# A change to a kernel

A Trainium2 kernel in raw Bass. Each change is traced through the code before it is run; then its result is given, and at the end why.

## The inputs

From the reference program:

~~~python
D_MODEL = 1024
BATCH = 1
SEQ = 512
DEPTH = 1
GRID_W = 64
N_MEM = 256
HEAD_DIM = 64
NA_HEADS = 6
NA_WIDTH = NA_HEADS * HEAD_DIM
NA_WIN_ROWS = 8
NA_WIN_COLS = 16
RW_HEADS = 6
RW_WIDTH = RW_HEADS * HEAD_DIM
DECAY_LORA = 64
AAA_LORA = 64
GATE_LORA = 128
MEM_HEADS = 4
MEM_WIDTH = MEM_HEADS * HEAD_DIM
N_BRANCH = 3
N_EXPERTS = 16
EC_CAPACITY = 2
EXPERT_FF = 2 * D_MODEL
RMS_EPS = 1e-6
GN_EPS = 64e-5
IN_WIDTHS = (NA_WIDTH, NA_WIDTH, NA_WIDTH, RW_WIDTH, RW_WIDTH, RW_WIDTH, DECAY_LORA, AAA_LORA, GATE_LORA, MEM_WIDTH, D_MODEL, D_MODEL, D_MODEL)
D_IN = sum(IN_WIDTHS)
CHUNK = 64
MIX_A_WIDTH = D_MODEL // 2
MIX_B_WIDTH = D_MODEL - MIX_A_WIDTH
A_GROUPS = 8
A_GROUP_DIM = MIX_A_WIDTH // A_GROUPS
A_BLOCK = 128
B_HEADS = 8
B_HEAD_DIM = MIX_B_WIDTH // B_HEADS
B_LEFT_CHUNKS = 8
B_BAND = (B_LEFT_CHUNKS + 1) * CHUNK
REL_CLIP = 128
PEER_HEADS = 8
PEER_NKEYS = 128
PEER_EXPERTS = PEER_NKEYS * PEER_NKEYS
PEER_QDIM = 256
PEER_HALF = PEER_QDIM // 2
EPS = 1e-6
def setup_inputs(seed=0):
    out = dict(first_inputs(seed))
    for name, value in second_inputs(seed + 1).items():
        if name != "x":
            out[name + "_2"] = value
    return out
def setup_inputs(seed=0):
    import zlib
    import numpy as np
    out = dict(_drawn_inputs(seed))
    spreads = {}
    factors = {'norm_mix_g': 3.11,
     'norm_mem_g': 8.0,
     'na_rpb': 5.493,
     'rw_mu_w': 7.635,
     'rw_w2': 2.843,
     'rw_a0': 3.193,
     'rw_k_k': 27.675,
     'rw_k_a': 4.714,
     'rw_ln_g': 23.326,
     'rw_ln_b': 18.137,
     'norm_ffn_g': 3.375,
     'ln_mix_g_2': 3.97,
     'gmlp_norm_g_2': 20.282,
     'q_norm_g_2': 8.0,
     'k_norm_g_2': 8.0,
     'rel_bias_2': 24.149,
     'ln_ffn_g_2': 64.0,
     'gmlp_b_s_2': 3.545}
    for name, (base, spread) in spreads.items():
        noise = np.random.default_rng([zlib.crc32(name.encode()), seed]).standard_normal(out[name].shape)
        drawn = base * np.exp(spread * noise) if base else spread * noise
        out[name] = jnp.asarray(drawn.astype(out[name].dtype))
    for name, factor in factors.items():
        out[name] = (out[name] * factor).astype(out[name].dtype)
    return out
~~~

## The kernel

This version passes the check below. Parts that the changes do not touch are left out, as marked.

~~~python
import itertools
import math
import numpy as np
import concourse.bass as bass
from concourse import mybir
F32, F32R, I32, U32 = mybir.dt.float32, mybir.dt.float32r, mybir.dt.int32, mybir.dt.uint32
ACT, ALU, AX = mybir.ActivationFunctionType, mybir.AluOpType, mybir.AxisListType
ADD, SUB, MUL, MAX = ALU.add, ALU.subtract, ALU.mult, ALU.max
C_IDENT, C_ONES, C_M4, C_LVL, C_EYE, C_HEADS, C_SPREAD, C_SCAN, C_BD, C_IOTA, C_WM, C_EM, C_ES, C_END = (
    0, 128, 256, 512, 896, 960, 992, 1280, 1792, 1920, 2432, 2560, 2688, 2696)
(K_MIX, K_MEM, K_FFN, K_MIX2, K_FFN2, K_MU, K_MUWA, K_W0, K_A0, K_KK, K_KA, K_RK, K_LNG, K_LNB, K_QN, K_KN, K_END) = (
    0, 8, 16, 24, 32, 40, 58, 60, 66, 72, 75, 78, 81, 84, 87, 88, 89)
# ... lines 13 to 32 left out
    def wait_ge(self, *names):
        for name in names:
            if name in self.c.point:
                self.at_least(*self.c.point[name])
            else:
                assert not self.c.strict, name
# ... lines 39 to 50 left out
    def mark(self, name):
        self.c.set(name, self.sem, self.n)
# ... lines 53 to 62 left out
class Tensor(Engine):
# ... lines 64 to 71 left out
    def split(self, out, pairs, name, st=True, sp=True):
        for k, (l, r) in enumerate(pairs):
            end = k == len(pairs) - 1
            self.mm(out, l[0], r[0], st and k == 0, False)
            self.mm(out, l[0], r[1], False, False)
            self.mm(out, l[1], r[0], False, sp and end, name if end else None)
class Lanes(Engine):
    def tt(self, o, a, b, op, name=None, free=False):
        free or self.own()
        self.done(self.e.tensor_tensor(o, a, b, op), name)
# ... lines 82 to 87 left out
    def stt(self, o, a, sc, b, o0, o1, name=None, free=False):
        free or self.own()
        self.done(self.e.scalar_tensor_tensor(out=o, in0=a, scalar=sc, in1=b, op0=o0, op1=o1), name)
    def cp(self, o, a, name=None, free=False):
        free or self.own()
        self.done(self.e.tensor_copy(o, a), name)
# ... lines 94 to 102 left out
    def ttr(self, o, a, b, scale, start, o0, o1, acc, name=None, free=False):
        free or self.own()
        self.done(self.e.tensor_tensor_reduce(out=o, in0=a, in1=b, scale=scale, scalar=start, op0=o0, op1=o1, accum_out=acc), name)
# ... lines 106 to 118 left out
    def act(self, o, a, f, name=None, **k):
        self.own()
        self.done(self.e.activation(o, a, f, **k), name)
# ... lines 122 to 124 left out
    def next(self, tag="", skip=0):
        self.n += skip
        n, k = self.n, len(self.ids)
        self.n += 1
        before = [(self.name, n - k)] if n >= k else list(self.first)
        return self.ids[n % k], (self.name, n), before
# ... lines 131 to 134 left out
def block_program(nc, I, O):
# ... lines 136 to 148 left out
    PS = [nc.alloc_psum_tensor(f"ps{i}", [128, 512], F32)[:, :] for i in range(8)]
# ... lines 150 to 157 left out
    def col(k, n=1):
        return cols[:, k:k + n]
    def row3(ap, n):
        return ap.rearrange("p (a b) -> p a b", a=1).to_broadcast([128, n, ap.shape[-1]])
    def w8(slot):
        return slot.rearrange("p (k c) -> p k c", k=8)
# ... lines 164 to 168 left out
    HB = [(L(f"wa_hi{i}", 12288 + 2048 * i, 8, 128, dt=F32R), L(f"wa_lo{i}", 13312 + 2048 * i, 8, 128, dt=F32R)) for i in range(2)]
    XNa, JKa = A("xn_a", 8192, 4, 1024), A("jk_a", 12288, 1024)
    pr, pk, pv = (A(n, 1542 * i, 3, 514) for i, n in enumerate(("p_r", "p_k", "p_v")))
# ... lines 172 to 175 left out
    T1, T3, T4, T5, T2 = (A(n, T1o + 1536 * i, 3, 512) for i, n in enumerate(("rw_t1", "rw_t3", "rw_t4", "rw_t5", "rw_t2")))
# ... lines 177 to 181 left out
    Tm, TT, X1 = (A(n, T1o + 1536 + 384 * i, 6, 64) for i, n in enumerate(("inv_t", "inv_tt", "inv_x")))
# ... lines 183 to 191 left out
    def chunk_of(n):
        return w8(ring[n // 2 % NS])[:, :, 128 * (n % 2):128 * (n % 2) + 128]
    def dv_chunk(dv, n):
        hi, lo = HB[n % 2]
# ... lines 196 to 201 left out
        else:
            dv.cp(hi, w)
        dv.tt(lo, w, hi.bitcast(F32), SUB, name=("wlo", n))
    def chunk_pairs(n):
        hi, lo = HB[n % 2]
        return [((hi[:, k, :], lo[:, k, :]), (h2[0][:, k, :], h2[1][:, k, :])) for k in range(8)]
    def pe_start(pe):
# ... lines 209 to 213 left out
        for k, pair_ in enumerate(chunk_pairs(0)):
            pe.wait_ge(("wlo", 0), ("hlo", k))
            pe.split(PS[0], [pair_], ("proj", 0), k == 0, k == 7)
        for n in range(1, 11):
# ... lines 218 to 220 left out
            pe.split(PS[n % 8], chunk_pairs(n), ("proj", n))
    def dv_start(dv):
# ... lines 223 to 230 left out
        dv.recip(sc, sc, name="inv_a")
# ... lines 232 to 234 left out
        for c in range(8):
            dv.wait_ge(("hhi", c))
            dv.stt(h2[1][:, c, :], PS[c], col(K_MIX + c), h2[0][:, c, :].bitcast(F32), MUL, SUB, name=("hlo", c))
        for n in range(11):
            dv_chunk(dv, n + 1)
    def ac_start(ac):
# ... lines 241 to 248 left out
        ac.act(sc, sc, ACT.Sqrt, name="std_a")
        ac.wait_ge("inv_a", ("x", 3))
        ac.act(XNa[:, 3, :], X[:, 3, :], ACT.Copy, scale=sc[:, 3:4], name=("xn_a", 3))
        ac.wait_ge("cols")
        for c in range(8):
            ac.wait_ge(("tr_h", c))
            ac.act(h2[0][:, c, :], PS[c], ACT.Copy, scale=col(K_MIX + c), name=("hhi", c))
            if c == 4:
                ac.wait_ge(("tile", 0))
                ac.act(HB[1][0], chunk_of(1), ACT.Copy, name="whi_1")
        for n in range(11):
            ac.wait_ge(("proj", n))
            ac.act(dst11[n], PS[n % 8], ACT.Copy, name=("evict_in", n))
# ... lines 262 to 278 left out
    def pe_filler(pe):
        turn = Turn("fill", FB, [("evict_in", 10)])
        for m in range(35):
# ... lines 282 to 285 left out
            for k in range(8):
                pe.split(PS[b], pairs[k:k + 1], ("proj", n) if k == 7 else None, k == 0, k == 7)
# ... lines 288 to 296 left out
        for _ in range(MEM_LAG):
# ... lines 298 to 315 left out
    def dv_filler(dv):
# ... lines 317 to 334 left out
        for _ in range(MEM_LAG - 2):
            yield
        turn = Turn("fill", FB)
        turn.n = 38
        for c in range(8):
            b, use, _ = turn.next()
            if c % 2:
                dv.wait_ge(("mem_tr", c))
                dv.ts(mT[:, c, :], PS[b][:, 0:256], col(K_MEM + c), MUL, name=use)
                dv.mark(("mem_t", c))
            yield
    def ac_filler(ac):
        turn = Turn("fill", FB)
        free = [None, None]
        for m in range(35):
# ... lines 350 to 359 left out
            else:
                ac.act(SB[q], PS[b], ACT.Copy, scale=0.125 if m < 3 or m >= 9 else 1.0, name=use)
            if 6 <= m < 9:
# ... lines 363 to 370 left out
                ac.act(SB[q], PS[b], ACT.Copy, name=use)
# ... lines 372 to 380 left out
        ac.act(sc, sc, ACT.Sqrt, name="mem_std")
        for _ in range(MEM_LAG - 1):
            yield
        for c in range(8):
            b, use, _ = turn.next()
            if c % 2 == 0:
                ac.wait_ge(("mem_tr", c), "mem_n")
                ac.act(mT[:, c, :], PS[b][:, 0:256], ACT.Copy, scale=col(K_MEM + c), name=use)
                ac.mark(("mem_t", c))
            yield
        for half in range(2):
            for a in range(2):
# ... lines 393 to 396 left out
                ac.act((mk, mv)[half][:, a, :], PS[b][:, 0:256], ACT.Copy, name=use)
# ... lines 398 to 425 left out
    def steps_of(d, prep, matrix, chunks, fill):
        for n in prep(d):
            fill(n)
        before = iter(())
        for j in range(4):
            for n, _ in enumerate(matrix(d, j)):
# ... lines 432 to 438 left out
        for _ in before:
# ... lines 440 to 453 left out
        b, use, before = turn.next()
# ... lines 455 to 471 left out
    def ac_prep(ac, turn, d):
# ... lines 473 to 477 left out
        for c in range(3):
            b, use, _ = turn.next()
            ac.wait_ge(("w_ps", d, c))
            ac.act(T3[:, c, :], PS[b], ACT.Sigmoid, bias=col(K_W0 + 3 * d + c), name=use)
            b, use, _ = turn.next()
            ac.wait_ge(("a_ps", d, c))
            ac.act(T2[:, c, :], PS[b], ACT.Sigmoid, bias=col(K_A0 + 3 * d + c), name=use)
        ac.mark(("sig", d))
        yield PREP[2]
        b, use, _ = turn.next()
# ... lines 488 to 494 left out
        ac.act(T5, T5, ACT.Exp, name=("e0", d))
        ac.act(T3, T4, ACT.Exp, scale=-1.0, name=("e1", d))
        ac.act(T4, T4, ACT.Exp, name=("e2", d))
# ... lines 498 to 502 left out
    def dv_prep(dv, turn, d):
        dv.signals(f"dve_rw{d}")
        fw = slice(None, None, None) if d == 0 else slice(None, None, -1)
        lo = 0 if d == 0 else 2
        def delta(out, p):
            dv.tt(out, p[:, :, lo:lo + 512], p[:, :, 1:513], SUB)
# ... lines 509 to 512 left out
        dv.tt(T5[:, 0, :], pw[:, lo:lo + 512], pw[:, 1:513], SUB)
        dv.stt(T5[:, 1, fw], T5[:, 0, :], col(K_MUWA + d), pw[:, 1:513], MUL, ADD, name=("mix_w", d))
        yield PREP[0]
        delta(T1, pk)
        for c in range(3):
            dv.stt(K[:, c, fw], T1[:, c, :], col(K_MU + (d * 3 + 1) * 3 + c), pk[:, c, 1:513], MUL, ADD, name=("k_mix", d))
        yield PREP[1]
        turn.next(skip=5)
        for c in range(3):
            dv.ts(T1[:, c, :], K[:, c, :], col(K_KK + c), MUL, name=("kk", d))
        dv.wait_ge(("a_ps", d, 2), ("w_ps", d, 2))
        dv.tt(T5, T1, T1, MUL, name=("kk_sq", d))
# ... lines 525 to 528 left out
        for c in range(3):
            dv.stt(R[:, c, fw], P2[:, c, :], col(K_MU + d * 9 + c), pr[:, c, 1:513], MUL, ADD, name=("r_mix", d))
# ... lines 531 to 538 left out
        dv.tt(T5, T4, T3, SUB, name=("e0_in", d))
# ... lines 540 to 557 left out
        for c in range(3):
            dv.stt(AR[:, c, :, 0:128], T1[:, c, :].rearrange("p (j t) -> p j t", j=4), -1.0,
# ... lines 560 to 569 left out
        dv.cp(PC, T4[:, :, 63:512:64], name=("prep", d))
    def po_prep(po, d):
        lo = 0 if d == 0 else 2
        fw = slice(None, None, None) if d == 0 else slice(None, None, -1)
# ... lines 574 to 577 left out
        po.tt(P1, pv[:, :, lo:lo + 512], pv[:, :, 1:513], SUB)
        for c in range(3):
            po.ts(P1[:, c, :], P1[:, c, :], col(K_MU + (d * 3 + 2) * 3 + c), MUL)
# ... lines 581 to 585 left out
        for c in range(3):
            po.ts(P1[:, c, :], T2[:, c, :], 1.0, SUB, col(K_KA + c), MUL)
        po.ts(P1, P1, 1.0, ADD)
        po.tt(K, K, P1, MUL, name=("k_new", d))
# ... lines 590 to 592 left out
        for c in range(3):
            po.ts(P1[:, c, :], P1[:, c, :], col(K_RK + c), MUL, name=("rkr", d))
        yield PREP[4]
        po.wait_ge(("kk_n", d))
        po.tt(T2, T2, T1, MUL, name=("b_vec", d))
# ... lines 598 to 600 left out
    HG = [slice(3 * g, 3 * g + 3) for g in range(2)]
    HALF = [slice(64 * q, 64 * q + 64) for q in range(2)]
# ... lines 603 to 612 left out
    def pe_matrix(pe, turn, d, j):
        jt = slice(128 * j, 128 * j + 128)
        M4, ATok, At, U0 = bufs(j)
        for hs in M4H:
# ... lines 617 to 621 left out
            for i, c in enumerate(hs):
                for m, src in enumerate((T2, K)):
                    lo = 256 * i + 128 * m
                    for e in range(2):
                        for q in range(2):
                            pe.mm(PS[banks[e]][HALF[q], lo:lo + 128], src[HALF[e], c, 128 * j + 64 * q:128 * j + 64 * q + 64],
# ... lines 628 to 630 left out
        for n, src in enumerate((None, T2, K, VV)):
# ... lines 632 to 641 left out
        for g in range(2):
# ... lines 643 to 648 left out
            for n in range(3):
                nc_ = slice(64 * n, 64 * n + 64)
# ... lines 651 to 676 left out
        b, use, before = turn.next()
# ... lines 678 to 695 left out
        b, use, before = turn.next()
# ... lines 697 to 702 left out
    def ac_matrix(ac, turn, d, j):
# ... lines 704 to 707 left out
        for n in range(4):
            b, use, _ = turn.next()
            ac.wait_ge(("tok_ps", d, j, n), *last_chunk(d, j))
            ac.act(ATok[:, n, :], PS[b][:, 0:384], ACT.Copy, name=use)
            ac.mark(("tok", d, j, n))
        yield
        def t_out(n, g):
            ac.wait_ge(("t_ps", d, j, n, g))
            ac.act(Tm[:, HG[g], :], heads(PS[TB[g]][:, 0:192]), ACT.Copy, name=("t", d, j, n, g))
# ... lines 717 to 720 left out
        for n in range(1, 6):
            for g in range(2):
                b, use, _ = turn.next()
                ac.wait_ge(("x_ps", d, j, n, g))
                ac.act(X1[:, HG[g], :], heads(PS[b][:, 0:192]), ACT.Copy, name=use)
# ... lines 726 to 732 left out
        b, use, _ = turn.next()
# ... lines 734 to 736 left out
        ac.act(MV, PS[b][:, 0:384], ACT.Copy, name=use)
        ac.mark(("mv", d, j))
        yield
        for q in range(2):
            b, use, _ = turn.next()
            ac.wait_ge(("dec_ps", d, j, q))
            ac.act(At[:, :, HALF[q]], heads(PS[b][:, 0:192]), ACT.Copy, name=use)
            ac.mark(("at", d, j, q))
        yield
        b, use, _ = turn.next()
        ac.wait_ge(("u0_ps", d, j))
        ac.act(U0, PS[b][:, 0:384], ACT.Copy, name=use)
# ... lines 749 to 752 left out
    def dv_matrix(dv, turn, d, j):
# ... lines 754 to 763 left out
        for _ in range(4):
            turn.next()
        yield
        for g, q in enumerate(HG):
# ... lines 768 to 771 left out
        for g, q in enumerate(HG):
            b, use, _ = turn.next()
            dv.wait_ge(("t_ps", d, j, 0, g))
            dv.cp(TT[:, q, :], heads(PS[b][:, 0:192]), name=use)
            dv.mark(("tt", d, j, 0, g))
            yield
        for n in range(1, 6):
# ... lines 779 to 781 left out
            for g, q in enumerate(HG):
# ... lines 783 to 793 left out
    def po_matrix(po, d, j):
# ... lines 795 to 797 left out
        for n in range(1, 6):
# ... lines 799 to 801 left out
            level(po, BT[n], slice(0, 6), n, M4, name=("masked", d, j, n))
        for i in range(26):
            yield
    def pe_chunks(pe, turn, d, j):
        M4, ATok, At, U0 = bufs(j)
        for q in range(2):
# ... lines 808 to 822 left out
            for p in range(3):
                pc = slice(64 * p, 64 * p + 64)
                for e in range(2):
                    hc = slice(64 * (2 * p + e), 64 * (2 * p + e) + 64)
                    pe.mm(PS[b][HALF[e], pc], ATok[r, 1, hc], U[r, hc], True, False)
                for e in range(2):
                    hc = slice(64 * (2 * p + e), 64 * (2 * p + e) + 64)
# ... lines 830 to 837 left out
            for p in range(3):
                oc = slice(64 * p, 64 * p + 64)
# ... lines 840 to 848 left out
    def dv_chunks(dv, turn, d, j):
# ... lines 850 to 852 left out
        for q in range(2):
# ... lines 854 to 870 left out
            if d == 0:
                o = yS[:, :, 64 * n:64 * n + 64]
                dv.cp(o, heads(PS[b0][:, 0:192]), name=use0)
# ... lines 874 to 888 left out
        for _ in range(6):
            yield
    mx = A("mem_x", 0, 2, 1024)
    def sp_rw(sp):
        fill = Filler(sp_filler(sp))
        def prep(d):
# ... lines 895 to 899 left out
            yield from PREP
# ... lines 901 to 916 left out
        turn = Turn("pb", PB, [("evict_in", 10), ("hlo", 7)])
# ... lines 918 to 923 left out
        turn = Turn("pb", PB)
# ... lines 925 to 930 left out
        turn = Turn("pb", PB)
# ... lines 932 to 939 left out
    def halve(dv, src, hi, lo, name=None):
        dv.cp(hi, src)
        dv.tt(lo, src, hi.bitcast(F32), SUB, name=name)
# ... lines 943 to 949 left out
    def kv_operands(half, a, k):
        w = w8(ring[(MEM_T + half) % NS])
        q = slice(128 * a, 128 * a + 128)
# ... lines 953 to 998 left out
        ps, use, before = out_bank(("var",))
# ... lines 1000 to 1015 left out
    def dv_out(dv):
        def mean(c):
            ps, use, _ = out_bank(("mean", c))
            dv.wait_ge(("mean_ps", c))
            dv.stt(yS[:, c, :], ps, -1.0 / 64, yS[:, c, :], MUL, ADD, name=use)
            dv.tt(N3[:, c, :], yS[:, c, :], yS[:, c, :], MUL, name=("sqd", c))
        def spread(c):
# ... lines 1023 to 1025 left out
            dv.ts(yS[:, c, :], yS[:, c, :], col(K_LNG + c), MUL, col(K_LNB + c), ADD)
# ... lines 1027 to 1037 left out
        ps, use, _ = out_bank(("var",))
# ... lines 1039 to 1059 left out
        ac.act(N5, lg, ACT.Sigmoid, name="sig_g")
# ... lines 1061 to 1068 left out
        st, tt = mid_turns()
# ... lines 1070 to 1104 left out
        st, tt = mid_turns()
# ... lines 1106 to 1136 left out
    def ac_mid(ac):
        ac.signals("act_mid")
        st, tt = mid_turns()
        between = ac_out(ac)
        for u in range(23):
            next(between, None)
            if u < 20:
                g, hp, i = UNITS1[u]
                n = QKV[g][3]
                for e in range(2):
# ... lines 1147 to 1150 left out
                    if g == "na":
                        ac.act(P, P, ACT.Exp, bias=m, scale=-1.0, accum_out=l, name=("mid_e", u, e))
# ... lines 1153 to 1157 left out
            if 2 <= u < 22:
# ... lines 1159 to 1162 left out
                for e in range(2):
# ... lines 1164 to 1167 left out
                    ac.act(prob_set((g, hp))[e][:, 0:n, 128 * i:128 * i + 128], PS[b][:, 0:128 * n].rearrange("p (a b) -> p a b", a=n),
                           ACT.Copy, name=use)
# ... lines 1170 to 1184 left out
    def ac_btile(ac, m, tile, taken, n0=0):
        hi, lo = HB2[m % 2]
        ac.wait_ge(("tile", tile))
        ac.wait_ge((taken, m - 2) if m >= 2 else ("mid_o_ps", "na", 1 + m))
        ac.act(hi, w8(ring[tile % NS]), ACT.Copy, name=(taken, "hi", m))
    def dv_btile(dv, m, tile, taken):
        hi, lo = HB2[m % 2]
        dv.wait_ge((taken, "hi", m))
        dv.tt(lo, w8(ring[tile % NS]), hi.bitcast(F32), SUB, name=(taken, "lo", m))
    mg = A("merged", 13824, 8, 512)
    sgs = [A(f"gates{i}", o, 6, 512) for i, o in enumerate((4608, 7680, 0, 10752))]
# ... lines 1196 to 1198 left out
    def sp_merge(sp):
# ... lines 1200 to 1202 left out
        sp_tile(sp, 28, [("br", "lo", 0)])
# ... lines 1204 to 1212 left out
        for t in range(4, 8):
            sp_tile(sp, 25 + t, [("br", "lo", t - 3)])
        sp.wait_ge(("mgd", 3))
        sp.dma(rt, I["rt"].rearrange("p (a b) -> p a b", a=8), "router", "router")
    def pe_merge(pe):
        pe.signals("pe_out")
        turn = Turn("out", list(range(8)), MID_END)
        for f2 in range(4):
            hi, lo = HB2[f2 % 2]
            for a in range(2):
                for br in range(3):
                    b, use, before = turn.next()
                    q = slice(128 * a, 128 * a + 128)
                    pe.wait_ge(("br", "lo", f2), "yh", ("ob", 14), *before)
                    pe.split(PS[b], [((hi[:, k, q], lo[:, k, q]), (YH[:, k, :], YL[:, k, :])) for k in range(KC[br][0], sum(KC[br]))],
                             ("br_ps", f2, a, br))
            pe.mark(("br", f2))
        turn = Turn("wo", list(range(7)), [("out", 23)])
        for n in range(4):
            m = 4 + n
            hi, lo = HB2[m % 2]
            for i in range(4):
                b, use, before = turn.next()
                q = slice(128 * i, 128 * i + 128)
                pe.wait_ge(("br", "lo", m), "mg_lo", *before)
                pe.split(PS[b][:, 0:256], [((YH[:, k, q], YL[:, k, q]), (hi[:, k, :], lo[:, k, :])) for k in range(8)], ("wo_ps", n, i))
# ... lines 1239 to 1259 left out
    def dv_merge(dv):
        dv.signals("dve_out")
        turn = Turn("out", list(range(8)))
# ... lines 1263 to 1276 left out
        dv.cp(YH[:, 0:4, :], mg[:, 0:4, :])
        dv.tt(YL[:, 0:4, :], mg[:, 0:4, :], YH[:, 0:4, :].bitcast(F32), SUB)
        dv.wait_ge("mg_hi")
        dv.tt(YL[:, 4:8, :], mg[:, 4:8, :], YH[:, 4:8, :].bitcast(F32), SUB, name="mg_lo")
        dv_btile(dv, 5, 30, "br")
        turn = Turn("wo", list(range(7)))
# ... lines 1283 to 1302 left out
    def ac_norm(ac, i, junk, sq, col0=0, of=None):
# ... lines 1304 to 1307 left out
        ac.act(q, q, ACT.Sqrt, name=(sq, "std", i))
# ... lines 1309 to 1316 left out
    def ac_merge(ac):
# ... lines 1318 to 1322 left out
        ac.act(YH[:, 4:8, :], mg[:, 4:8, :], ACT.Copy, name="mg_hi")
# ... lines 1324 to 1354 left out
    def sp_moe(sp):
        for n, src in enumerate(expert_tiles()):
# ... lines 1357 to 1359 left out
            elif s < 8:
                sp.wait_ge(("wo_ps", 3, 3), ("br", "lo", 7))
            elif s < 11:
                sp.wait_ge(("br", "lo", s - 3))
# ... lines 1364 to 1376 left out
    def pe_moe(pe):
# ... lines 1378 to 1395 left out
        for c in range(8):
            for fh in range(2):
                for bk, busy in ((GBK, "silu"), (UBK, "gated")):
                    for k2 in range(4):
                        for e2 in range(2):
                            w = slots[n_ % NE].rearrange("p (k c) -> p k c", k=2)
                            orow = slice(64 * e2, 64 * e2 + 64)
# ... lines 1403 to 1421 left out
            for f2 in range(8):
                for e2 in range(2):
                    w = slots[n_ % NE].rearrange("p (k c) -> p k c", k=2)
                    orow = slice(64 * e2, 64 * e2 + 64)
# ... lines 1426 to 1439 left out
    def dv_moe(dv):
# ... lines 1441 to 1445 left out
        dv.tt(lgt, l3, bc(mxs.rearrange("p (a b) -> p a b", b=1), 16), SUB, name="logits")
# ... lines 1447 to 1451 left out
        dv.cp(aff[0:16, :], PS[0][0:16, :], name="aff")
        for n in range(8):
            q = slice(8 * n, 8 * n + 8)
# ... lines 1455 to 1457 left out
        dv.cp(idxf[0:16, :], idxu[0:16, :])
        for n, (src, dst) in enumerate(((top, tv8), (idxf, ti8))):
# ... lines 1460 to 1463 left out
            dv.cp(dst, PS[1][:, 8 * n:8 * n + 8], name=f"picked{n}")
        dv.cp(ii8, ti8, name="route_end")
        xt = Turn("moe_x", XBK)
        def turn_x(c):
            for k4 in range(2):
# ... lines 1469 to 1472 left out
                for q in range(4):
                    k = 4 * k4 + q
                    dv.ts(XT[c % 2][:, k, :], PS[b][:, 128 * q:128 * q + 128], col(K_FFN + k), MUL, name=use if q == 3 else None)
# ... lines 1476 to 1497 left out
    def ac_moe(ac):
        ac.signals("act_moe")
        ac.wait_ge("logits")
        ac.act(lgt, lgt, ACT.Exp, name="exp_r")
        xt = Turn("moe_x", XBK)
        xt.next(), xt.next()
        for c in range(8):
            for fh in range(2):
# ... lines 1506 to 1510 left out
                for f4 in range(2):
# ... lines 1512 to 1516 left out
                    ac.act(AT[:, f0:f0 + 4, :], PS[b].rearrange("p (a b) -> p a b", a=4), ACT.Copy, name=use)
# ... lines 1518 to 1520 left out
            for n in range(2):
                ac.wait_ge(("down_ps", c))
                if c >= 2:
                    ac.wait_ge(("put_ps", c - 2, 3, 1))
                ac.act(YE[c % 2][:, 512 * n:512 * n + 512], PS[DBK[n]], ACT.Copy, name=("ye", c))
            xt.next(skip=7)
    def M(name, off, *shape, dt=F32):
        assert off + int(np.prod(shape)) <= WORDS - D0, (name, off, shape)
        return T(name, D0 + off, *shape, dt=dt)
    XN = [M(f"xn{i}", o, 1024) for i, o in enumerate((0, 1024, 14336, 15360))]
    TN = [M(f"xn_mix{i}", 16384 + 1024 * i, 1024) for i in range(2)]
    gate_sq, gate_sp = M("gate_sq", 14336, 512), [M(f"gate_sp{i}", 14848 + 512 * i, 512) for i in range(2)]
    QT = [M("query0", 4096, 16, 256), M("query1", 23600, 16, 256)]
    sk = M("sub_keys", 8192, 16, 128)
    k2_, v2 = M("k_2", 10240, 4, 512), M("v_2", 12288, 4, 512)
    gT, aT = M("g_t", 14336, 8, 256), M("a_t", 16384, 8, 256)
    uv, fT = M("gate_uv", 18432, 2, 2, 512), M("f_t", 18432, 8, 256)
    ws = M("w_s", 20480, 8, 128)
    cand, rowb = M("cand", 21504, 256), M("row_gain", 21760, 1024)
    qk = M("qk_rows", 23600, 2, 2, 512)
    PT2 = [M(f"prob_t2_{i}", 23600 + 1024 * i, 4, 256) for i in range(2)]
    Pb2 = [M(f"prob_2_{i}", 25648 + 512 * i, 512) for i in range(3)]
    JK = M("jk", 25648, 1024)
# ... lines 1544 to 1549 stand in the diff
        return (s + 1) % NS if s < TILES else (s - TILES) % 2
    def ring2(s):
        return ring[slot2(s)]
    def sp_tile2(sp, p, m):
        s = TILES * p + m
        if s < NS:
            sp.wait_ge(("moe", (369, 370, 383)[s]))
        else:
            sp.wait_ge(("used", s - (NS if s < TILES else 2)))
        sp.dma(ring2(s), I["wt2"][m], f"ring{slot2(s)}", ("tile2", s))
    def sp_bias(sp, p, h):
        if h >= 2:
            sp.wait_ge(("am", p, 2 * h - 3))
        elif p:
            sp.wait_ge(("am", 0, 12 + 2 * h + 1))
        else:
            sp.wait_ge(("moe", 383))
        sp.dma(ab[h % 2], I["abias"][:, 512 * h:512 * h + 512], f"bias{h % 2}", ("bias", p, h))
    def sp_pass(sp, p):
        for m in range(3):
# ... lines 1570 to 1577 left out
            sp_tile2(sp, p, m)
        sp.wait_ge(("n3", "x", 2 * p + 1))
        sp.dma(rowb, I["rows"][:, 1024:2048], "row_gain", ("ffn_g", p))
        sp_bias(sp, p, 0)
        sp_bias(sp, p, 1)
        for m in range(6, 9):
            sp_tile2(sp, p, m)
        for h in range(2, 8):
            sp_bias(sp, p, h)
            if h < 6 - p:
                sp_tile2(sp, p, 7 + h)
        for m in range(13 - p, 14):
            sp_tile2(sp, p, m)
        if p == 0:
            sp.dma(sk, I["skT"].rearrange("p (a b) -> p a b", a=16), "sub_keys", "sub_keys")
        for m in range(14, 22):
            sp_tile2(sp, p, m)
            if p == 0 and m == 14:
                sp.wait_ge(("xn3g", 1))
                sp.dma(rowb, I["rows"][:, 0:1024], "row_gain", ("final_g", 1))
# ... lines 1598 to 1610 stand in the diff
            yield
        for _ in range(3):
            yield
        for c2 in range(4):
            b, use, before = turn.next()
            pe.wait_ge(("n3", 2 * p + 1), *before)
            for x in range(4):
                pe.tr(PS[b][:, 128 * x:128 * x + 128], TN[x % 2][:, 128 * (2 * c2 + x // 2):128 * (2 * c2 + x // 2) + 128], ident,
                      ("g_ps", p, c2) if x == 3 else None)
            if c2 % 2:
                yield
        for m in range(5):
            yield from project(m)
        def turn_rows(x):
            for j in range(2):
                b, use, before = turn.next()
                pe.wait_ge(("qk_n", p, x), *before)
                for c in range(4):
                    pe.tr(PS[b][:, 128 * c:128 * c + 128], qk[:, j, x, 128 * c:128 * c + 128], ident, ("qk_ps", p, x, j) if c == 3 else None)
            yield
        yield from turn_rows(0)
        yield from project(5)
        yield from turn_rows(1)
        filler = itertools.chain.from_iterable(project(m) for m in range(6, 10))
        for u in range(19):
            if u < 16:
                h, j = UNITS[u]
                r = slice(64 * (h % 2), 64 * (h % 2) + 64)
# ... lines 1639 to 1662 left out
            if u >= 4 and u % 2 == 0:
# ... lines 1664 to 1666 left out
                orow = slice(64 * (h % 2), 64 * (h % 2) + 64)
                pe.wait_ge(("pt", p, 2 * h + 1), ("v2", p, 1), *before)
                for k in range(n):
                    lo = 128 * max(0, k - 2 * p)
                    pe.mm(PS[b][orow, lo:256], v2[:, k, 64 * h:64 * h + 64], PT2[h % 2][:, k, lo:256], k == 0, k == n - 1,
                          ("o_ps2", p, h) if k == n - 1 else None)
            yield
        for m in range(O0, P0):
            b, use, before = turn.next()
            w = w8(ring2(TILES * p + m))
            for j in range(2):
                pe.wait_ge(("tile2", TILES * p + m), ("aT", p, 7), ("aG", p, 1), *before)
                for k in range(8):
                    pe.mm(PS[b][:, 256 * j:256 * j + 256], aT[:, k, 128 * j:128 * j + 128], w[:, k, :], k == 0, k == 7,
                          ("used", TILES * p + m) if j and k == 7 else None)
# ... lines 1682 to 1684 left out
        for c2 in range(4):
            b, use, before = turn.next()
            pe.wait_ge(("xn3", 2 * p + 1), *before)
            for x in range(4):
                pe.tr(PS[b][:, 128 * x:128 * x + 128], XN[2 * p + x % 2][:, 128 * (2 * c2 + x // 2):128 * (2 * c2 + x // 2) + 128], ident,
                      ("f_ps", p, c2) if x == 3 else None)
            if c2 % 2:
                yield
    def ac_pass(ac, p, turn, wide):
# ... lines 1694 to 1708 left out
        def out(m, dst, f, done, between=()):
# ... lines 1710 to 1713 left out
            ac.wait_ge(("used", TILES * p + m))
            if p and m == GV0:
                ac.wait_ge(("used", P0 + 7))
            ac.act(dst, pair(PS[b]), f, name=use)
            ac.mark(done)
            yield
        a, b_ = 2 * p, 2 * p + 1
        square("n2", a, ("x_block", a), a)
        yield
        square("n2", b_, ("x_block", b_), b_)
        square("n3", a, ("n3", "x", a), 4 + a)
        yield
        square("n3", b_, ("n3", "x", b_), 4 + b_)
        yield
        def features(name, src, dst, kcol):
            for c2 in range(4):
                b, use, _ = turn.next()
                if c2 % 2 == 0:
                    ac.wait_ge((src, p, c2))
                    for c in (2 * c2, 2 * c2 + 1):
                        ac.act(dst[:, c, :], PS[b][:, 256 * (c % 2):256 * (c % 2) + 256], ACT.Copy, scale=col(kcol + c), name=(name, p, c))
# ... lines 1735 to 1741 stand in the diff
                if x == 1 and n == 0:
                    head_root(0)
        for n in range(2):
            yield from out(V0 + n, v2[:, 2 * p:2 * p + 2, 256 * n:256 * n + 256], ACT.Copy, ("v2", p, n), [lambda: head_root(1)] if n == 0 else [])
            if n == 0:
                turn.next(), turn.next()
                yield
        for j in range(2):
            b, use, _ = turn.next()
            ac.wait_ge(("qk_ps", p, 1, j))
            ac.act(k2_[:, :, 128 * (2 * p + j):128 * (2 * p + j) + 128], PS[b].rearrange("p (a b) -> p a b", a=4), ACT.Copy,
                   scale=col(K_KN), name=use)
            ac.mark(("k2", p, j))
        yield
        filler = itertools.chain.from_iterable(
            out(6 + n, uv[:, :, n // 2, 256 * (n % 2):256 * (n % 2) + 256], ACT.Gelu_apprx_tanh, ("gate", p, n)) for n in range(4))
        sc = st8[:, 8:10]
        for u in range(19):
            if u < 16:
# ... lines 1761 to 1765 left out
                ac.act(P, P, ACT.Exp, bias=sm2(u)[0], scale=-1.0, accum_out=sm2(u)[1], name=("ae", p, u))
# ... lines 1767 to 1776 left out
            if u in (15, 16):
# ... lines 1778 to 1780 left out
                ac.act(aT[:, 0:4, 128 * j:128 * j + 128], PS[b].rearrange("p (a b) -> p a b", a=4), ACT.Copy, name=use)
                ac.mark(("aG", p, j))
            if 2 <= u < 18:
# ... lines 1784 to 1792 left out
                ac.act(PT2[h % 2][:, 0:n, 128 * j:128 * j + 128], PS[b][:, 0:128 * n].rearrange("p (a b) -> p a b", a=n), ACT.Copy, name=use)
# ... lines 1794 to 1802 left out
            ac.wait_ge(("x_2", p))
            root("x3", i, i)
            yield
        yield from features("f", "f_ps", fT, K_FFN2)
    def sm2(u):
        return small[:, 32 + u % 4:33 + u % 4], small[:, 36 + u % 4:37 + u % 4]
    def dv_pass(dv, p, turn, wide):
        a, b_ = 2 * p, 2 * p + 1
        def root(name, i, at):
            q = st8[:, at:at + 1]
            dv.wait_ge((name, "sq", i))
            dv.ts(q, q, 1.0 / 1024, MUL, 1e-6, ADD, name=(name, "var", i))
            dv.wait_ge((name, "std", i))
            dv.recip(q, q)
            return q
        def gain(i):
            q = root("n2", i, i)
            dv.ts(TN[i % 2], X[:, i, :], q, MUL)
            dv.wait_ge(("final_g", p))
            dv.tt(X[:, i, :], TN[i % 2], rowb, MUL, name=("n3", "x", i))
# ... lines 1823 to 1828 stand in the diff
        mixed(a)
# ... lines 1830 to 1835 stand in the diff
                if c2 % 2:
                    dv.wait_ge((src, p, c2))
                    for c in (2 * c2, 2 * c2 + 1):
# ... lines 1839 to 1845 stand in the diff
            dv.wait_ge(("qk", p, x))
            if p:
                dv.wait_ge(("used", P0 - 1))
            dv.tt(sq.rearrange("p (a b) -> p a b", a=2), w, w, MUL)
            dv.reduce(hs, sq.rearrange("p (a b) -> p a b", b=64), ADD)
            dv.ts(hs, hs, 1.0 / 64, MUL, 1e-6, ADD, name=("qk_var", p, x))
        def head_scale(x):
            dv.wait_ge(("qk_std", p, x))
            dv.recip(hs, hs)
            for j in range(2):
# ... lines 1856 to 1861 stand in the diff
                head_norm(m // 2)
            if m == 2:
# ... lines 1864 to 1875 stand in the diff
        turn.next(), turn.next()
        yield
        sc = st8[:, 8:10]
        for u in range(19):
            if u < 16:
                h, j = UNITS[u]
                i = 2 * p + j
                b, use, _ = turn.next()
                n = 128 * (i + 1)
                dv.wait_ge(("s_ps2", p, u), ("bias", p, h))
                if u >= 3:
# ... lines 1887 to 1892 stand in the diff
            if u == 11:
                dv.wait_ge(("gv_std", p))
                dv.recip(sc, sc)
                for j in range(2):
                    dv.wait_ge("gate_gain")
                    dv.stt(uv[:, j, 0, :], uv[:, j, 0, :], sc[:, j:j + 1], grow, MUL, MUL, name=("gv_n", p, j))
            if u in (12, 13):
                j = u - 12
                b, use, _ = turn.next()
                tmp = gate_sp[j]
                dv.wait_ge(("sp_ps", p, j), "b_s", ("gate", p, 3))
                dv.tt(tmp.rearrange("p (a b) -> p a b", a=8), PS[b].rearrange("p (a b) -> p a b", a=8),
                      bc(bs_.rearrange("p (a b) -> p a b", b=1), 64), ADD, name=use)
                dv.tt(uv[:, j, 1, :], uv[:, j, 1, :], tmp, MUL, name=("gu", p, j))
            if u in (15, 16):
                turn.next()
            if 1 <= u <= 16:
                w = u - 1
                l = sm2(w)[1]
# ... lines 1912 to 1917 left out
            if u >= 4 and u % 2 == 0:
                h = u // 2 - 2
                orow = slice(64 * (h % 2), 64 * (h % 2) + 64)
                b, use, _ = turn.next()
                dv.wait_ge(("o_ps2", p, h))
                dv.cp(aT[orow, 4 + h // 2, :], PS[b][orow, 0:256], name=use)
                dv.mark(("aT", p, h))
            yield
        for m in range(O0, P0):
# ... lines 1927 to 1929 left out
            dv.wait_ge(("used", TILES * p + m))
# ... lines 1931 to 1939 left out
        yield from features("f", "f_ps", fT, K_FFN2)
# ... lines 1941 to 1946 left out
    st_, siu, sif = M("top_s", 22784, 2, 16), M("top_i", 22816, 2, 16, dt=U32), M("top_if", 22848, 2, 16)
    posu, pai = M("pos", 22880, 16, dt=U32), M("pos_2", 22896, 2, 16, dt=U32)
    pf, e12, oh = M("pos_f", 22928, 2, 16), M("pick_i", 22960, 2, 16), M("onehot", 22992, 2, 16, 16)
    eidx = [M(f"eidx{i}", 28208 + 128 * i, 128, dt=I32) for i in range(2)]
    soft, dots = M("soft", 28464, 2, 128), M("dots", 28720, 2, 128)
    sc4, best = M("score", 28976, 2, 2, 128), M("best", 29488, 8, 16)
    diag = [T(f"diag{i}", o, 128) for i, o in enumerate((1792, 1936, 2064, 2192))]
    low, tot, inv = (small[:, 64 + 32 * n:96 + 32 * n] for n in range(3))
    io16 = cons[:, C_IOTA:C_IOTA + 16].rearrange("p (a b) -> p a b", a=1)
    EARLY = [M(f"gb{i}", 29744 + 2048 * i, 2048) for i in range(5)] + [M("gb5", 2048, 2048)]
    MIDDLE = [M(f"gb{6 + i}", o, 2048) for i, o in enumerate((10240, 12288, 16384))]
    THIRD = T("gb9", O_RING + 2 * 2048, 2048)
    LATE = [T(f"gb{10 + i}", O_RING + 2048 * i, 2048) for i in range(2)] + [M("gb12", 18432, 2048)]
    STEPS, GROW, ADD_LAG = 27, 236, 2
    VB = [6, 7]
    ROW_BUFFERS = [(t, 0, None) for t in EARLY] + [(THIRD, 0, ("used", 19))]
    ROW_BUFFERS += [(t, 172, ("used", TILES + P0 - 1)) for t in MIDDLE]
    ROW_BUFFERS += [(t, GROW, ("used", 2 * TILES - 1)) for t in LATE]
    def row_slots():
        held, slots = [None] * len(ROW_BUFFERS), []
        for n in range(512):
            s = min((held[s] is not None, held[s] if held[s] is not None else s, s) for s, (_, first, _) in enumerate(ROW_BUFFERS) if n >= first)[2]
# ... lines 1969 to 2025 left out
    def pe_peer(pe):
        pe.signals("pe_mix2")
        free = ["x_moe", ("act_t", 7, 1, 1), ("ye", 7)]
        turn, wide = Turn("b2a", list(range(6)), free), Turn("b2r", [6, 7], free)
        for _ in pe_pass(pe, 0, turn, wide):
            pass
        pe.signals("pe_peer")
        turn, wide, few, left = after_pass(turn, wide)
        second = pe_pass(pe, 1, turn, wide)
        for ev in peer_order():
            if ev[0] == "m":
                next(second, None)
            elif ev[0] == "p":
                p, m = ev[1:]
                s = TILES * p + P0 + m
                b, use, before = few.next()
                w = w8(ring2(s))
                pe.wait_ge(("tile2", s), ("f", p, 5), ("f", p, 7), *before)
                for a in range(2):
                    for k in range(8):
                        pe.mm(PS[b][:, 256 * a:256 * a + 256], w[:, k, 128 * a:128 * a + 128], fT[:, k, :], k == 0, k == 7,
                              ("used", s) if a and k == 7 else None)
# ... lines 2048 to 2076 left out
    def ac_peer(ac):
        ac.signals("act_mix2")
        turn, wide = Turn("b2a", list(range(6))), Turn("b2r", [6, 7])
        for _ in ac_pass(ac, 0, turn, wide):
            pass
        ac.signals("act_peer")
        turn, wide, few, _ = after_pass(turn, wide)
        second, banks = ac_pass(ac, 1, turn, wide), {}
        for ev in peer_order():
# ... lines 2086 to 2089 left out
            elif ev[0] == "q":
                p, m = ev[1:]
                b, use, _ = banks[("p", p, m)]
                ac.wait_ge(("used", TILES * p + P0 + m))
                ac.act(QT[p][:, 2 * m:2 * m + 2, :], pair(PS[b]), ACT.Copy, name=use)
                ac.mark(("query", p, m))
            elif ev[0] == "t":
# ... lines 2097 to 2101 left out
                ac.act(sc4[:, h % 2, :, :], PS[b][:, 0:256].rearrange("p (a b) -> p a b", a=2), ACT.Copy, name=use)
# ... lines 2103 to 2118 left out
            elif ev[0] == "w":
                for n in ev[1]:
# ... lines 2121 to 2123 left out
                    ac.act(d, d, ACT.Copy, scale=soft[:, i % 2, k:k + 1], name=("weight", n))
                    if n >= 4:
                        ac.wait_ge(("sum", n - 4))
                    ac.act(diag[n % 4], ident, ACT.Copy, scale=d, name=("diag", n))
            elif ev[0] == "out":
                i = ev[1]
                ac.wait_ge(("sum", 128 * i + 127), ("dot", 128 * i + 127))
                ac.act(XN[i][:, 512:1024], PS[VB[1]], ACT.Copy, name=("crossed", i))
    def dv_choose(dv, i, h):
# ... lines 2133 to 2146 left out
        dv.cp(sif, siu)
# ... lines 2148 to 2169 left out
        dv.cp(pf, pai)
# ... lines 2171 to 2178 left out
        dv.stt(eidx[i % 2][:, 16 * h:16 * h + 16], e12[:, 0, :], 128.0, e12[:, 1, :], MUL, ADD, name=("eidx", i, h))
# ... lines 2180 to 2188 left out
        turn, wide = Turn("b2a", list(range(6))), Turn("b2r", [6, 7])
        for _ in dv_pass(dv, 0, turn, wide):
            pass
        dv.signals("dve_peer")
        turn, wide, few, _ = after_pass(turn, wide)
# ... lines 2194 to 2320 left out
def layouts(a):
# ... lines 2322 to 2333 left out
    def col(v, n):
        return v.reshape(n, 128).T
    cols = [col(f["norm_mix_g"][0], 8), col(f["norm_mem_g"][0], 8), col(f["norm_ffn_g"][0], 8), col(f["ln_mix_g_2"][0], 8),
            col(f["ln_ffn_g_2"][0], 8), col(f["rw_mu_rkv"][0].reshape(-1), 18),
            np.concatenate([f["rw_mu_w"][0].T, f["rw_mu_a"][0].T], 0),
            col(f["rw_w0"][0].reshape(-1), 6), col(f["rw_a0"][0].reshape(-1), 6), col(f["rw_k_k"][0], 3), col(f["rw_k_a"][0], 3),
            col(f["rw_r_k"][0].reshape(-1), 3), col(f["rw_ln_g"][0], 3), col(f["rw_ln_b"][0], 3),
# ... lines 2341 to 2372 left out
def kernel(**inputs):
    import concourse.bacc as bacc
    from concourse.bass_utils import run_bass_kernel_spmd
    nc = bacc.Bacc("TRN2", target_bir_lowering=False, num_devices=1)
    arrays = {k: np.ascontiguousarray(v) for k, v in layouts(inputs).items()}
    I = {k: nc.dram_tensor("in_" + k, v.shape, mybir.dt.from_np(v.dtype), kind="ExternalInput").ap() for k, v in arrays.items()}
# ... lines 2379 to 2382 left out
~~~

## The check

Each version is built for the chip and then run in the instruction-level simulator with its race detector on. The run must end, and the outputs must be finite and agree with the reference within bounds. A version can fail by a data race, a semaphore race, a deadlock, NaN or inf, wrong values, a read of memory that it has not written, or a refusal by the build. The simulator fills memory that was never written with NaN and refuses most reads of bytes that still belong to an earlier tile.

## Change 1, to the kernel above

~~~diff
--- before.py
+++ after.py
@@ -1544,6 +1544,8 @@
     ab = [M(f"bias_2_{i}", 27184 + 512 * i, 512) for i in range(2)]
     q2, grow = T("q_2", 256, 4, 256), T("gate_gain", 1280, 512)
     bs_, hs, st8 = small[:, 160:168], small[:, 168:184], small[:, 8:32]
+    gH, gL = M("g_hi", 14336, 8, 256, dt=F32R), M("g_lo", 37936, 8, 256, dt=F32R)
+    W2S = [tuple(M(f"w2_{part}{i}", 29744 + 4096 * i + 2048 * x, 8, 256, dt=F32R) for x, part in enumerate(("hi", "lo"))) for i in range(2)]
     TILES = 22
     Q0, K0, V0, GV0, GU0, O0, P0 = 0, 2, 4, 6, 8, 10, 14
     def slot2(s):
@@ -1598,13 +1600,19 @@
     UNITS = [(h, j) for h in range(8) for j in range(2)]
     def pe_pass(pe, p, turn, wide):
         def rows_of(m, j, b):
+            if p == 0:
+                hi, lo = W2S[m % 2]
+                q = slice(128 * j, 128 * j + 128)
+                pe.split(PS[b][:, 256 * j:256 * j + 256], [((gH[:, k, q], gL[:, k, q]), (hi[:, k, :], lo[:, k, :])) for k in range(8)],
+                         ("used", m) if j else None)
+                return
             w = w8(ring2(TILES * p + m))
             for k in range(8):
                 pe.mm(PS[b][:, 256 * j:256 * j + 256], gT[:, k, 128 * j:128 * j + 128], w[:, k, :], k == 0, k == 7,
                       ("used", TILES * p + m) if j and k == 7 else None)
         def project(m):
             b, use, before = wide.next()
-            pe.wait_ge(("tile2", TILES * p + m), ("g", p, 5), ("g", p, 7), *before)
+            pe.wait_ge(("tile2", TILES * p + m) if p else ("w2lo", m), ("g", p, 5), ("g", p, 7), *before)
             rows_of(m, 0, b)
             yield
             rows_of(m, 1, b)
@@ -1735,7 +1743,14 @@
                     ac.mark(use)
                 else:
                     yield
-        yield from features("g", "g_ps", gT, K_MIX2)
+        if p == 0:
+            for c2 in range(4):
+                b, _, _ = turn.next()
+                ac.wait_ge(("g_ps", 0, c2))
+                for c in (2 * c2, 2 * c2 + 1):
+                    ac.act(gH[:, c, :], PS[b][:, 256 * (c % 2):256 * (c % 2) + 256], ACT.Copy, scale=col(K_MIX2 + c), name=("g_hi", c))
+        else:
+            yield from features("g", "g_ps", gT, K_MIX2)
         for x in range(2):
             for n in range(2):
                 yield from out(2 * x + n, qk[:, :, x, 256 * n:256 * n + 256], ACT.Copy, ("qk", p, x))
@@ -1823,6 +1838,15 @@
         def mixed(i):
             q = root("n3", i, 4 + i)
             dv.ts(TN[i % 2], X[:, i, :], q, MUL, name=("n3", i))
+        def split2(m):
+            if p == 0:
+                hi, lo = W2S[m % 2]
+                w = w8(ring2(m))
+                dv.wait_ge(("tile2", m))
+                if m >= 2:
+                    dv.wait_ge(("used", m - 2))
+                dv.cp(hi, w)
+                dv.tt(lo, w, hi.bitcast(F32), SUB, name=("w2lo", m))
         gain(a)
         yield
         gain(b_)
@@ -1830,6 +1854,7 @@
         yield
         mixed(b_)
         yield
+        split2(0)
         def features(name, src, dst, kcol):
             for c2 in range(4):
                 b, use, _ = turn.next()
@@ -1839,7 +1864,17 @@
                         dv.ts(dst[:, c, :], PS[b][:, 256 * (c % 2):256 * (c % 2) + 256], col(kcol + c), MUL, name=(name, p, c))
                     dv.mark(use)
                     yield
-        yield from features("g", "g_ps", gT, K_MIX2)
+        if p == 0:
+            for c2 in range(4):
+                b, use, _ = turn.next()
+                for c in (2 * c2, 2 * c2 + 1):
+                    dv.wait_ge(("g_hi", c))
+                    dv.stt(gL[:, c, :], PS[b][:, 256 * (c % 2):256 * (c % 2) + 256], col(K_MIX2 + c), gH[:, c, :].bitcast(F32), MUL, SUB,
+                           name=("g", 0, c))
+                dv.mark(use)
+            split2(1)
+        else:
+            yield from features("g", "g_ps", gT, K_MIX2)
         def head_norm(x):
             w = qk[:, :, x, :]
             sq = aT.rearrange("p a b -> p (a b)")[:, 1024 * x:1024 * x + 1024]
@@ -1856,6 +1891,7 @@
                 wj = qk[:, j, x, :].rearrange("p (a b) -> p a b", b=64)
                 dv.tt(wj, wj, bc(hs[:, 8 * j:8 * j + 8].rearrange("p (a b) -> p a b", b=1), 64), MUL, name=("qk_n", p, x))
         for m in range(4):
+            split2(m + 2)
             yield
             yield
             if m % 2:
@@ -1864,12 +1900,14 @@
                 head_scale(0)
         yield
         head_scale(1)
+        split2(6)
         yield
         for j in range(2):
             b, use, _ = turn.next()
             dv.wait_ge(("qk_ps", p, 0, j))
             dv.ts(q2[:, :, 128 * j:128 * j + 128], PS[b].rearrange("p (a b) -> p a b", a=4), col(K_QN), MUL, 0.125, MUL, name=use)
             dv.mark(("q2", p, j))
+        split2(7)
         yield
         yield
         yield
@@ -1887,6 +1925,8 @@
                     dv.wait_ge(("t_ps2", p, u - 3))
                 dv.ttr(Pb2[u % 3][:, 0:n], PS[b][:, 0:n], ab[h % 2][:, 384 - 128 * i:512], -1.0, 3.0e38, ADD, ALU.min, sm2(u)[0], name=use)
                 dv.mark(("am", p, u))
+            if u in (2, 4):
+                split2(7 + u // 2)
             if u == 10:
                 dv.wait_ge(("gv_sq", p, 1))
                 dv.ts(sc, sc, 1.0 / 512, MUL, 1e-6, ADD, name=("gv_var", p))
~~~

### Trace

1. The diff, hunk by hunk.
- Hunk 1: new views `gH` (M 14336, 8×256, F32R), `gL` (M 37936, 8×256) and `W2S[i]` hi/lo (M 29744 + 4096i + 2048x, 8×256).
- Hunk 2: `rows_of` for p = 0 uses `pe.split` on (`gH`, `gL`) × `W2S[m % 2]` and names ("used", m) on j = 1. `project` waits ("w2lo", m) in place of ("tile2", m).
- Hunk 3: in pass 0 ScalarE writes all eight `gH[:, c, :]` from PSUM, named ("g_hi", c).
- Hunk 4: `split2(m)` on VectorE reads `ring2(m)`, writes `W2S[m % 2]`, names ("w2lo", m).
- Hunk 5: `split2(0)`.
- Hunk 6: VectorE writes `gL[:, c, :]`, named ("g", 0, c), marks the bank, then `split2(1)`.
- Hunks 7 to 9: `split2(2..5)` in the m loop, `split2(6)`, `split2(7)`, and `split2(8)`, `split2(9)` at u = 2, 4.

2. Addresses in words. `W2S[0]` covers 29744–33839, `W2S[1]` 33840–37935, `gL` 37936–39983. `EARLY` gb0..gb4 run from 29744 to 29744 + 5·2048 = 39984, so the `M` assert holds. The new views alias gb0..gb4, and `gH` covers 14336–16383, the range of `gT`, `XN[2]`, `XN[3]`, `gate_sq` and `gate_sp`.

3. Legality. ScalarE writing F32R from PSUM has the form of the printed ("hhi", c) line; the `stt` has one PSUM tensor input and a pointer scalar, which the Trainium skill's page "PSUM — Partial Sum Buffer" allows (at most one tensor input from PSUM). The matmul takes a 128×128 stationary operand and 256 moving columns, both F32R, into half a bank. Each operand is legal.

4. Accumulation. `split` sets start only at k = 0, first product, and stop at k = 7, third product: 24 matmuls. Group j = 1 starts in the same bank after group j = 0 has ended, and its start clears bits, not data, so columns 0:256 keep their sums. The products are hi·hi, hi·lo and lo·hi, with `lo = w − hi` and `gL = PS·gain − gH`. Only lo·lo is dropped.

5. Turn counts. Each engine calls `turn.next()` four times in the new block, as `features` did, so bank numbers stay aligned. Dropped yields cost nothing in pass 0, which runs under `for _ in ...: pass`.

6. PSUM banks of "g_ps". ScalarE waits ("g_ps", 0, c2), then reads both halves. VectorE reads half c after `wait_ge(("g_hi", c))`. For c2 = 0: ScalarE reads columns 0:256 (c = 0), then 256:512 (c = 1). VectorE, released by ("g_hi", 0), reads columns 0:256 of the same bank while ScalarE may be reading 256:512. Is that ordered? No printed wait puts VectorE's c = 0 read after ("g_hi", 1) or ScalarE's c = 1 read after ("g", 0, 0). The same page says two engines on one bank and quadrant collide, reads against reads and disjoint columns included. In the passing code each bank had one reader, chosen by `c2 % 2`; at the start, ("hhi", c) and ("hlo", c) use a whole bank per c, in order. This is a new unordered pair on all four banks, c2 = 0 to 3. Whether the detector counts two reads as a conflict is not stated; the pair changes no data in a functional simulation.

7. Release of those banks. `dv.mark(use)` follows the read of c = 2c2 + 1, which waited ("g_hi", 2c2 + 1), so both engines are finished before TensorE reuses the bank.

8. TensorE's reads of `gH`, `gL`. `project` waits ("g", 0, 5) and ("g", 0, 7), both now on VectorE's counter; ("g", 0, 7) follows ("g_hi", 7) and all earlier `gL` writes. Closed by that wait.

9. `W2S` reuse. `split2(m)` waits ("used", m − 2), set by the last matmul that reads `W2S[m % 2]`. m = 2 waits ("used", 0); m = 9 waits ("used", 7). Matmuls complete in program order, so the overwrite is ordered.

10. Ring slots. `slot2(s) = (s + 1) % NS`; `sp_moe` lists three first-use points, so NS = 3. The DMA of tile s waits ("used", s − 3), which follows ("w2lo", s − 3), VectorE's last read of that slot. VectorE waits ("tile2", m) before reading. Ordered both ways.

11. Cycle check, first part. VectorE order: `split2(0)`, `gL`, `split2(1)`, (2), (3), `head_norm(0)`, (4), `head_scale(0)`, (5), `head_norm(1)`, `head_scale(1)`, (6), `q2`, (7). TensorE order: project 0–4, `turn_rows(0)`, project 5, `turn_rows(1)`. `head_norm(0)` needs ("qk", 0, 0), so projects 0 and 1, whose splits precede it. `head_scale(0)` needs ScalarE's `head_root(0)`, after `out(2)`, needing ("used", 2): split 2 is done. `head_norm(1)` needs project 3. `head_scale(1)` needs `head_root(1)` inside `out(V0)`, at most ("used", 4), and project 4 needs split 4, done. `split2(6)` needs ("used", 4), `split2(7)` needs ("used", 5); project 5 follows `turn_rows(0)`, released by `head_scale(0)`. No cycle here.

12. Tiles 3 to 7 against the SP queue. Tiles 6–8 are issued after ("n3", "x", 1) and the two bias loads; tile 6 waits ("used", 3), tile 7 ("used", 4), tile 8 ("used", 5). All are met before the u loop. Tile 9 comes after `sp_bias(2)`, which waits ("am", 0, 1), then ("used", 6). VectorE marks ("am", 0, 1) at u = 1, and calls `split2(9)` at u = 4, so that edge points forward.

13. Cycle check in the u loop. `split2(8)` at u = 2 waits ("used", 6), `split2(9)` at u = 4 waits ("used", 7). Each project has two filler steps, eight in all. With one step per u from u = 0, project 6 ends at u = 1, project 7 at u = 3, project 8 starts at u = 4 and project 9 at u = 6, each after its split. That also gives ("gate", 0, 3) in time for u = 12. A cycle would form if TensorE's ("used", 6) stood behind a wait for VectorE work that follows `split2(8)`, or ("used", 7) behind one for VectorE work that follows `split2(9)`. The lines that advance `filler` (1639–1662) are left out.

14. First writes to the aliased bytes. `split2(0)` writes 29744–33839 after ("tile2", 0), which follows ("moe", 369) only; `split2(1)` follows ("moe", 370). VectorE has by then passed `gain`, which depends on ("x_block", a). What the expert stage holds in 29744–39983 is in lines left out. TensorE's "g_ps" comes behind `free`, so `gH` and `gL` are written after "x_moe" and ("ye", 7).

15. Later users. The `EARLY` buffers have no gate (`(t, 0, None)`), but a gather needs `eidx`, which derives from the queries at m ≥ 14, after ("used", 9) in TensorE order. `gate_sq` is written near u = 10 over `gH`, whose last reader is project 9, the same last reader `gT` had, under the same name ("used", 9) that ScalarE's `out(9)` waits for.

16. Weighing. Data dependences on `W2S`, the ring, `gH` and `gL` close on printed waits, and no cycle shows. The one fault the printed lines show is step 6: ScalarE and VectorE reading one PSUM bank with nothing between them, met first in time and unordered on every schedule. It fails the check only if the detector treats a read pair on one bank as a conflict, which the skill's rule for the chip supports. A data race is forecast, with a pass the next most likely outcome.

Verdict before the run: it fails with a data race (chance of passing: 42 in 100).

### Result

The version failed with a data race.

~~~text
PsumBankConflict: PSUM bank conflict (core 0): DVE READ(ps0) and the earlier Activation READ(ps0) both use PSUM bank 0, partitions 0-31, and nothing orders them: the earlier instruction is Activation instruction #510 and engine DVE is only synchronized with Activation instructions through #509.
Prior Instruction I-19466 : ACT Activation wait:S[act_mix2]>=9 out=[dt.float32r@g_hi_210_set+256:[[2048, 128], [1, 256]]] in=[dt.float32@ps0_set+256:[[512, 128], [1, 256]], 0, dt.float32@cols_50_set+25:[[89, 128], [1, 1]], 0] func=ActivationFunctionType.Copy  update:S[act_mix2]++1
Current Instruction I-14511 : DVE TensorScalarPtr wait:S[dve_mix2]>=16 out=[dt.float32r@g_lo_211_set:[[2048, 128], [1, 256]]] in=[dt.float32@ps0_set:[[512, 128], [1, 256]], dt.float32@cols_50_set+24:[[89, 128], [1, 1]], dt.float32@g_hi_210_set:[[2048, 128], [1, 256]]] op0=AluOpType.mult reverse0=False op1=AluOpType.subtract reverse1=False apply_transpose=False is_tensor_scalar_addr=False is_scalar_tensor_tensor=True is_tensor_tensor_scan=False negate_second_output=False  update:S[dve_mix2]++1
~~~

## Trying a fix

Step 6 found it: Activation #510 is the ("g_hi", 1) read of ps0 columns 256:512, and DVE, synchronized through #509, that is ("g_hi", 0), reads columns 0:256. A repair can put both VectorE reads behind the bank's second ScalarE read, for every c2.

~~~diff
--- before.py
+++ after.py
@@ -1869,5 +1869,5 @@
                 b, use, _ = turn.next()
                 for c in (2 * c2, 2 * c2 + 1):
-                    dv.wait_ge(("g_hi", c))
+                    dv.wait_ge(("g_hi", 2 * c2 + 1))
                     dv.stt(gL[:, c, :], PS[b][:, 256 * (c % 2):256 * (c % 2) + 256], col(K_MIX2 + c), gH[:, c, :].bitcast(F32), MUL, SUB,
                            name=("g", 0, c))
~~~

Both VectorE reads of a bank now follow both ScalarE reads, on all four banks, and the bank is still released by VectorE's mark. ScalarE waits only for ("g_ps", 0, c2) in this block, so no cycle arises. The risk lies in what the first fault may have hidden: ("used", 6) and ("used", 7) in the u loop depend on left-out filler lines, and later users of the aliased ranges were not reached. A pass is the more likely result. Chance of passing: 79 in 100.

The patched version passed the check.

The run confirms that ordering both VectorE reads after the bank's second ScalarE read cures the fault; the patched version was not run on a chip. The patch gives up only the overlap of VectorE's first read with ScalarE's second, which was the fault. The forecast says ScalarE "waits only for" ("g_ps", 0, c2) in this block; `act` also runs `self.own()`, a wait on ScalarE's own counter, which closes no cycle either.

## Why change 1 failed

The rule is that of the Trainium skill's page "PSUM — Partial Sum Buffer": two engines on one bank and quadrant collide, two reads and disjoint columns included. Before the change, `features` gave each bank one reader by `c2 % 2`. On a chip, reads that overlap would be harmed (not run): that page reports status 1004 and wrong data for colliding readers.

The trace in hindsight. Step 6 decided it. The result settles the doubt of steps 6 and 16: the detector does count two reads of one bank and quadrant by two engines, with nothing ordering them, as a conflict. The patched version differs only in that wait, so its pass also shows that the simulator found no cycle in the u loop (step 13) and no race on the aliased bytes (step 14); both steps rested on left-out lines. Step 10 inferred NS = 3 from three wait points, which stand in `sp_tile2`, as `(369, 370, 383)[s]` under `if s < NS`, and not in `sp_moe` as the step has it; that attribution is false.

To carry over. When a change makes two engines access one PSUM bank in the same 32-partition quadrant, check that every access of the one is ordered, in either direction, against every access of the other, and not only against the access to the same slice; reads of disjoint columns collide too.
